# A change to a kernel

A Trainium2 kernel in raw Bass. Each change is traced through the code before it is run; then its result is given, and at the end why.

## The inputs

From the reference program:

~~~python
D_MODEL = 1024
BATCH = 1
SEQ = 512
DEPTH = 1
CHUNK = 64
Q_BLOCK = 128
N_MEM = 256
MIX_WIDTH = D_MODEL
FOX_WIDTH = MIX_WIDTH // 2
HGRN_WIDTH = MIX_WIDTH - FOX_WIDTH
FOX_HEAD_DIM = 64
FOX_HEADS = FOX_WIDTH // FOX_HEAD_DIM
HGRN_KEY_DIM = 128
HGRN_HEADS = HGRN_WIDTH // HGRN_KEY_DIM
HGRN_VAL_DIM = HGRN_WIDTH // HGRN_HEADS
X_HEADS = 4
X_HEAD_DIM = D_MODEL // X_HEADS
D_FF = 4 * D_MODEL
EPS = 1e-6
SPLITS = (FOX_WIDTH, FOX_WIDTH, FOX_WIDTH, FOX_HEADS, HGRN_WIDTH, HGRN_WIDTH, HGRN_WIDTH, HGRN_WIDTH)
IN_COLS = sum(SPLITS)
DEPTH_2 = 2
GRID_W = 64
POOL_WINDOWS = (2, 4, 8, 16)
N_POOL_GROUPS = 4
POOL_GROUP_DIM = D_MODEL // 8
POOL_DIM = N_POOL_GROUPS * POOL_GROUP_DIM
ATT_HEADS = 8
ATT_KV_HEADS = 2
ATT_HEAD_DIM = D_MODEL // 16
ATT_Q_DIM = ATT_HEADS * ATT_HEAD_DIM
ATT_KV_DIM = ATT_KV_HEADS * ATT_HEAD_DIM
ROPE_THETA = 10000.0
EVEN_IN_DIM = POOL_DIM + ATT_Q_DIM + 2 * ATT_KV_DIM
EVEN_MIX_DIM = POOL_DIM + ATT_Q_DIM
MLSTM_HEADS = 8
CONV_K = 5
def setup_inputs(seed=0):
    out = dict(first_inputs(seed))
    for name, value in second_inputs(seed + 1).items():
        if name != "x":
            out[name + "_2"] = value
    return out
def setup_inputs(seed=0):
    import zlib
    import numpy as np
    out = dict(_drawn_inputs(seed))
    spreads = {}
    factors = {'norm_mix_g': 3.332,
     'hgrn_lb_logits': 8.0,
     'hgrn_norm_g': 6.187,
     'norm_x_g': 8.0,
     'norm_mem_g': 8.0,
     'norm_ff_g': 2.985,
     'ev_b_pool_2': 6.106,
     'ev_q_gain_2': 8.0,
     'ev_k_gain_2': 8.0,
     'od_conv_b_2': 25.502}
    for name, (base, spread) in spreads.items():
        noise = np.random.default_rng([zlib.crc32(name.encode()), seed]).standard_normal(out[name].shape)
        drawn = base * np.exp(spread * noise) if base else spread * noise
        out[name] = __import__('jax').numpy.asarray(drawn.astype(out[name].dtype))
    for name, factor in factors.items():
        out[name] = (out[name] * factor).astype(out[name].dtype)
    return out
~~~

## The kernel

This version passes the check below. Parts that the changes do not touch are left out, as marked.

~~~python
from contextlib import ExitStack
import numpy as np
import concourse.bass as bass
from concourse import mybir
F32 = mybir.dt.float32
F32R = mybir.dt.float32r
BF16 = mybir.dt.bfloat16
U32 = mybir.dt.uint32
ALU = mybir.AluOpType
ACT = mybir.ActivationFunctionType
AX = mybir.AxisListType.X
P = 128
D = 1024
S = 512
KC = D // P
TB = S // P
M_MEM = 256
EPS = 1e-6
UC = 256
FF1 = 4096
FF2 = 2816
FOX_H, FOX_D = 8, 64
# ... lines 23 to 32 left out
V_MIX, V_X, V_MEM, V_FF, V_FINAL, V_LB, V_HG, V_BPOOL, V_SPOOL, V_CW, V_CB, V_QG, V_KG = (
# ... lines 34 to 37 left out
    def add(w, k0, kc, c0, cols, blocks=2):
# ... lines 39 to 92 left out
UNITS, AT = plan()
N_UNITS = len(UNITS)
BLOCK0 = [sum(u[5] for u in UNITS[:n]) for n in range(N_UNITS + 1)]
# ... lines 96 to 110 left out
V_FILL = (BLOCK0[AT["od_in"][0] + 10], BLOCK0[AT["od_in"][0] + 13])
def bank(b):
    if FOX_FILL[0] <= b < FOX_FILL[1]:
        return 2 + b % 2
    return 4 + b % 2 if V_FILL[0] <= b < V_FILL[1] else b % 4
def last_in_bank(b):
# ... lines 117 to 123 stand in the diff
    _q += _count
ATT = {
    "fox": dict(heads=FOX_H, step0=0, pv0=0, pvh=1, q0=Q0["mix"], col0=0),
    "cross": dict(heads=X_H, step0=32, pv0=8, pvh=2, q0=Q0["x_att"], col0=0),
    "grid": dict(heads=GA_H, step0=48, pv0=16, pvh=1, q0=Q0["ev_mix"], col0=4),
# ... lines 129 to 131 left out
NORMS = {n: i for i, n in enumerate(("mix", "x", "ff1", "ev", "ff2_0", "od", "ff2_1"))}
# ... lines 133 to 139 left out
def head_banks(h, d):
    return {(6, 1): (4, 5), (7, 1): (2, 3)}.get((h, d), (6, 7))
ADA_RING = 4
QUAD = 4
QROWS = P // QUAD
# ... lines 145 to 158 stand in the diff
    n = AT[name][0]
    return n, starts[starts.index(n) + 1]
def add(i, count):
    return count if i is None else i + count
HALVED = range(AT["xkv"][0], AT["xo"][0])
# ... lines 164 to 170 left out
def bass_block_pair(nc, a, out):
# ... lines 172 to 179 left out
    raw = [place(f"raw{i}", [P, KC, UC], F32)[0] for i in range(2)]
    wH = [place(f"wH{i}", [P, KC, UC], F32R)[0] for i in range(2)]
    wL = [place(f"wL{i}", [P, KC, UC], F32R)[0] for i in range(2)]
    xT = place("xT", [P, KC, S], F32)[0]
    hnH, HN = place("hnH", [P, KC, S], F32R)
    hnL = place("hnL", [P, KC, S], F32R)[0]
    uH, UHOFF = place("uH", [P, KC, S], F32R)
    uL, ULOFF = place("uL", [P, KC, S], F32R)
# ... lines 188 to 190 left out
    cols = place("cols", [P, P], F32)[0]
# ... lines 192 to 200 left out
    R, ROFF = [], []
# ... lines 202 to 210 left out
    ssum, SSOFF = place("ssum", [P, S], F32)
    gsum, GSOFF = place("gsum", [P, S], F32)
    AR = top[0]
    assert BASE + AR + 57600 <= 229344, AR
    ident = cst[:, C_IDENT, :]
# ... lines 216 to 222 left out
    lbt = small[:, 24:40]
    condq = adab[:, 96:96 + D // QROWS]
# ... lines 225 to 244 left out
    vrow = place("vrow", [P, P], F32, AR + 16384)[0]
# ... lines 246 to 255 left out
    qe = [place(f"qe{o}", [P, S], F32R, AR + 2048 * o)[0] for o in range(4)]
    qd = [place(f"qd{o}", [P, S], F32R, AR + 8192 + 2048 * o)[0] for o in range(4)]
    ke = [place(f"ke{o}", [P, S], F32R, UHOFF + 2048 * o)[0] for o in range(4)]
    kdd = [place(f"kdd{o}", [P, S], F32R, SQOFF[0] if o == 3 else ULOFF + 2048 * o)[0] for o in range(4)]
# ... lines 260 to 354 left out
    with ExitStack() as ctx:
        pairs = [ctx.enter_context(nc.psum_tensor(f"ps{i}", [P, 2, S], F32)) for i in range(4)]
        ps = [pairs[i // 2][:, i % 2, :] for i in range(8)]
# ... lines 358 to 364 left out
        def sem(name):
            return ctx.enter_context(nc.semaphore(name))
        raw_in = [sem(f"raw_in{i}") for i in range(2)]
        w_hi, w_lo = sem("w_hi"), sem("w_lo")
        blk_done = sem("blk_done")
        blk_taken = sem("blk_taken")
        op_t, op_hi, op_lo, odd_lo = sem("op_t"), sem("op_hi"), sem("op_lo"), sem("odd_lo")
        sq_done, sq_added, sum_done, root_done, inv_done, bc_done = (
# ... lines 373 to 378 stand in the diff
        gstep = sem("gstep")
        sc_done, mx_done, ex_done, pn_done, tp_done, pt_done, pv_done = (
            sem("sc_done"), sem("mx_done"), sem("ex_done"), sem("pn_done"), sem("tp_done"), sem("pt_done"), sem("pv_done"))
        f_hi = sem("f_hi")
        f_l, f_rows, rows_out, f_bc = sem("f_l"), sem("f_rows"), sem("rows_out"), [sem(f"f_bc{i}") for i in range(2)]
# ... lines 384 to 415 left out
        def weight_view(name):
            if "." in name:
                name, layer = name.split(".")
                w = a[name][int(layer)]
            else:
                w = a[name][0]
            return w.rearrange("(k p) n -> p k n", p=P)
        @block.sync
        def _(sp):
            def load(n, value=None, src=None):
                w, k0, kc, c0, c, _ = UNITS[n]
                if n in HALVED:
                    wv = weight_view(w)
                    sp.wait_ge(w_lo, halves(n - 1) - 1)
                    sp.dma_start(raw[n % 2][:, 0:kc // 2, 0:c], wv[:, k0:k0 + kc // 2, c0:c0 + c]).then_inc(raw_first[n % 2], 16)
                    sp.wait_ge(w_lo, halves(n - 1))
                    sp.dma_start(raw[n % 2][:, kc // 2:kc, 0:c], wv[:, k0 + kc // 2:k0 + kc, c0:c0 + c]).then_inc(raw_in[n % 2], 16)
                    return
                if n >= 2:
                    sp.wait_ge(w_lo, halves((n if value is None else value) - 1))
                if src is None:
                    src = weight_view(w)[:, k0:k0 + kc, c0:c0 + c]
                sp.dma_start(raw[n % 2][:, 0:kc, 0:c], src).then_inc(raw_in[n % 2], 16)
            def loads(first, last):
                for n in range(first, last):
                    load(n)
            sp.dma_start(cst[:, 0:1, :], a["const"][0:1].rearrange("c p m -> p c m")).then_inc(cst_in, 16)
            sp.dma_start(vrow[V_MIX:V_MIX + 8, :], a["norm_mix_g"].rearrange(
# ... lines 444 to 450 stand in the diff
                if h >= 2:
                    sp.wait_ge(mx_done, TB * (h - 1))
                sp.dma_start(fbc[h % 2][:], frows[h:h + 1, :].to_broadcast([P, S])).then_inc(f_bc[h % 2], 16)
            loads(1, FOX_UNIT + 2)
# ... lines 455 to 459 left out
            for h in range(2, FOX_H):
                load(FOX_UNIT + h)
# ... lines 462 to 470 left out
            sp.wait_ge(op_lo, Q0["mix"] + 8)
            for mb in range(2):
                sp.dma_start(mtok[:, mb, :], a["mem"][0, mb * P:(mb + 1) * P, :]).then_inc(mem_in, 16)
# ... lines 474 to 485 left out
            sp.wait_ge(op_lo, Q0["x_att"] + 8)
# ... lines 487 to 527 left out
            sp.wait_ge(op_lo, Q0["ev_mix"] + 8)
# ... lines 529 to 533 left out
            sp.wait_ge(op_lo, Q0["od_norm"] + 8)
# ... lines 535 to 564 left out
        def _(pool):
# ... lines 566 to 577 left out
            def odd_lows(name, hi, lo, shifted=True):
                q0 = Q0[name + "_norm"]
                for j in ODD:
                    pool.wait_ge(op_hi, q0 + j + 1)
                    src = R[j // 2 % 2][:] if shifted else norm_tile(j)
# ... lines 583 to 649 left out
            for grp, w in enumerate(WINDOWS):
# ... lines 651 to 653 left out
                src, half = pu[:, grp, :], 1
                for lev in range(grp + 1):
# ... lines 656 to 661 left out
                    src, half = dst[:], 2 * half
# ... lines 663 to 728 left out
        def _(act):
            acts = [0]
            def chain(ins):
                acts[0] += 1
                ins.then_inc(astep, 1)
                act.wait_ge(astep, acts[0])
            def high(n, i=None, du=0, db=0):
                if n >= N_UNITS:
                    return
                _, _, kc, _, c, _ = UNITS[n]
                if n in HALVED:
                    act.wait_ge(raw_first[n % 2], 16 * ((n - HALVED[0]) // 2 + 1))
                act.wait_ge(raw_in[n % 2], add(None if i is None else i * (8 * du), 16 * (n // 2 + 1)))
                if n >= 2:
                    act.wait_ge(blk_done, add(None if i is None else i * db, BLOCK0[n - 1]))
                nc.scalar.activation(wH[n % 2][:, 0:kc, 0:c], raw[n % 2][:, 0:kc, 0:c], ACT.Copy).then_inc(w_hi, 1)
            def squares(name, b, js, gain=None):
                for j in js:
                    act.wait_ge(blk_taken, TAKEN[b + j + 1])
                    for g in range(1 if gain is None else 2):
# ... lines 749 to 754 left out
                        scale = gain(j) if g else 1.0
                        nc.scalar.activation(sq[q % 2][:], xT[:, j, :], ACT.Square, scale=scale).then_inc(sq_done, 1)
            def highs_and_squares(n, name, b, first=0, gain=None, raw=None):
                def raw_highs(js):
                    if raw is not None:
                        q0, dst, scale = raw
# ... lines 761 to 795 left out
            def shared_highs(name, unit, shift=None, to=hnH):
                odd0 = len(ODD) * SHARED.index(name)
                for j in range(KC):
                    tq[0] += 1
                    src, bias, ready = norm_tile(j), None if shift is None else shift(j), (op_t, tq[0])
                    if j in ODD and shift is not None:
# ... lines 802 to 805 left out
                        src, bias, ready = R[j // 2 % 2][:], None, (op_t, tq[0])
# ... lines 807 to 865 left out
            def grid_attention(beside):
                step0 = ATT["grid"]["step0"]
                ns = GA_H * TB
                for s in range(ns + 10):
# ... lines 870 to 885 left out
                    if s - 1 in SUMS_STEP:
# ... lines 887 to 890 left out
                        nc.scalar.activation(gsc[:], ps[SUMS_BANK[o]][:], ACT.Copy).then_inc(g_sc, 1)
                    if s in beside:
                        beside[s]()
                    if s >= 16 and s % 8 == 0:
                        o = s // 8 - 2
                        act.wait_ge(g_out, o + 1)
                        nc.scalar.activation(uH[:, 4 + o, :], gout[:], ACT.Copy).then_inc(op_hi, 1)
# ... lines 898 to 900 left out
            def fox_attention():
                ns = FOX_H * TB
                for s in range(ns + 7):
                    t = s - 3
                    if 0 <= t < ns:
# ... lines 906 to 909 left out
                        nc.scalar.activation(probs(t // TB, t % TB), ps[6 + t % 2][:, 0:w].rearrange("p (b t) -> p b t", t=P),
                                             ACT.Copy).then_inc(pt_done, 1)
# ... lines 912 to 926 left out
                    if s == 27:
                        act.wait_ge(blk_taken, TAKEN[FOX_FILL[0] + 12])
                        nc.scalar.activation(gq[:], gq[:], ACT.Silu).then_inc(h_act, 1)
                        nc.scalar.activation(gg[:], gg[:], ACT.Silu).then_inc(h_act, 1)
                        nc.scalar.preload_act_table_set("natural_log_exp_and_others")
                    if s == 29:
                        act.wait_ge(h_in, 16)
                        nc.scalar.activation(hsum[:], hraw[:], ACT.Copy).then_inc(h_cast, 1)
                    if s >= ns:
                        first_decays(s - ns)
                    for o in outputs("fox", s - 5):
                        act.wait_ge(pv_done, 2 * o + 2)
                        nc.scalar.activation(uH[:, o, :], ps[o % 2][:], ACT.Copy).then_inc(op_hi, 1)
            def decays_high(h):
# ... lines 941 to 943 left out
                nc.scalar.activation(lnH[h % 2][:], ps[4][:].rearrange("p (c d) -> p c d", c=TB), ACT.Copy).then_inc(h_lh, 1)
            def decay(h, g):
                act.wait_ge(h_x, 9 * h + g + 1)
                if g == 0:
                    if h >= 2:
                        act.wait_ge(h_pl, 8 * (h - 1))
                    else:
                        act.wait_ge(blk_done, FOX_FILL[1])
                if g == 4 and h >= 2:
                    act.wait_ge(h_st, 3 * (h - 1))
                if g < 8:
                    to = dd[h % 2][:, 4 * (g // 4):4 * (g // 4) + 4, g % 4 * P:(g % 4 + 1) * P]
                    src = ps[4 + (g + 1) % 2][:].rearrange("p (l t) -> p l t", l=4)
                else:
                    if h:
                        act.wait_ge(h_kd, h)
                    to, src = ed[:], ps[5][:]
                nc.scalar.activation(to, src, ACT.Exp).then_inc(h_e, 1)
# ... lines 962 to 970 left out
            for name, r0, count in rows:
                src = a[name]
                nd = len(src.shape)
                flat = {1: "a -> a", 2: "a b -> (a b)", 3: "a b c -> (a b c)"}[nd]
                src = src if nd == 1 else src.rearrange(flat)
                act.dma_start(vrow[r0:r0 + count, :], src.rearrange("(r m) -> r m", m=P)).then_inc(vec_in, 16)
            for name, r0 in (("ev_q_gain_2", V_QG), ("ev_k_gain_2", V_KG)):
                for half in range(2):
                    act.dma_start(vrow[r0:r0 + 1, half * 64:half * 64 + 64], a[name][0:1, :]).then_inc(vec_in, 16)
# ... lines 980 to 982 left out
            act.dma_start(fbias[0:8, :], a["fox_f_bias"].rearrange("a b -> b a")).then_inc(vec_in, 16)
            act.dma_start(gbias[96:128, :], a["od_gate_b_2"].rearrange("a b -> b a")).then_inc(vec_in, 16)
            act.wait_ge(setup_d, 1)
            nc.scalar.activation(warm, eps, ACT.Sqrt)
# ... lines 987 to 1020 stand in the diff
                    act.wait_ge(blk_taken, TAKEN[BLOCK0[5]])
                    chain(nc.scalar.activation(frow[1][:], fz[:], ACT.Abs))
                    chain(nc.scalar.activation(frow[1][:], frow[1][:], ACT.Exp, scale=-1.0))
                    nc.scalar.activation(frow[1][:], frow[1][:], ACT.Ln, bias=ones[0:FOX_H, 0:1]).then_inc(f_l, 1)
            fox_attention()
            for h in range(HG_H):
                if h == 0:
                    high(AT["out"][0] + 1)
# ... lines 1029 to 1032 left out
                if h:
                    act.wait_ge(h_o, h)
                    nc.scalar.activation(ho[:, h - 1, :], ps[head_bank(h - 1)][:], ACT.Copy).then_inc(h_os, 1)
# ... lines 1036 to 1038 left out
                nc.scalar.activation(kdT[:], ps[6][:, 0:384].rearrange("p (c d) -> p c d", c=3), ACT.Copy).then_inc(h_kts, 1)
# ... lines 1040 to 1044 left out
            for h in range(HG_H):
                if h == HG_H - 1:
                    act.wait_ge(h_o, HG_H)
                    nc.scalar.activation(ho[:, HG_H - 1, :], ps[head_bank(HG_H - 1)][:], ACT.Copy).then_inc(h_os, 1)
# ... lines 1049 to 1052 left out
            nc.scalar.activation(hstat[:, 0:16], ps[4][:, 0:16], ACT.Sqrt, bias=eps, scale=1.0 / P).then_inc(h_rs, 1)
# ... lines 1054 to 1061 left out
            nc.scalar.activation(mstat[:, 4:6], mstat[:, 0:2], ACT.Sqrt, bias=eps, scale=1.0 / D).then_inc(m_root, 1)
# ... lines 1063 to 1091 left out
            def first_unit():
                for c in range(2):
                    act.wait_ge(blk_taken, t0 + c + 1)
                    act.wait_ge(op_lo, Q0["ff1_norm"] + KC)
                    nc.scalar.activation(T[(q0 + c) % 2][:], R[c][:], ACT.Square).then_inc(relu_done, 1)
                for c in range(2):
                    act.wait_ge(relu_done, c + 1)
                    nc.scalar.activation(hnH[:, c, :], T[(q0 + c) % 2][:], ACT.Copy).then_inc(op_hi, 1)
            def squared_relu(i, last=False, first=0):
                for u in range(first, 8):
                    if u < 4:
                        for c in range(2):
                            act.wait_ge(blk_done, i * 16 + (b0 + 2 * u + c + 1))
                            act.wait_ge(blk_taken, i * 16 + (t0 + 2 * u + c - 1))
                            nc.scalar.activation(R[c][:], ps[(b0 + 2 * u + c) % 4][:], ACT.Relu).then_inc(relu_done, 1)
# ... lines 1107 to 1110 left out
                    if u < 4:
                        for c in range(2):
                            act.wait_ge(blk_taken, i * 16 + (t0 + 2 * u + c + 1))
                            nc.scalar.activation(hnH[:, 2 * u + c, :], T[(q0 + c) % 2][:], ACT.Copy).then_inc(op_hi, 1)
# ... lines 1115 to 1119 left out
            highs_and_squares(n0 + 28, "ev", b0 + 56, 1, lambda j: cols[:, V_FINAL + j:V_FINAL + j + 1],
                              raw=(Q0["ev_raw"], uH, lambda j: gm[:, j:j + 1]))
# ... lines 1122 to 1161 left out
            def pool_high(j):
# ... lines 1163 to 1166 left out
                nc.scalar.activation(T[j % 2][:], ps[3 * (j % 2)][:], ACT.Identity, bias=cols[:, V_BPOOL + j:V_BPOOL + j + 1],
                                     scale=cols[:, V_SPOOL + j:V_SPOOL + j + 1]).then_inc(op_t, 1)
# ... lines 1169 to 1308 left out
        def _(dve):
            steps = [0]
            def chain(ins):
                steps[0] += 1
                ins.then_inc(dstep, 1)
                dve.wait_ge(dstep, steps[0])
# ... lines 1315 to 1326 left out
            def residual_and_sums(b, name, gate=None, twice=False, raw=None, beside={}):
                def raw_low(j):
                    if raw is not None:
                        q0, dstH, dstL, scale = raw
                        dve.wait_ge(op_hi, q0 + j + 1)
                        nc.vector.scalar_tensor_tensor(out=dstL[:, j, :], in0=xT[:, j, :], scalar=scale(j),
                                                       in1=dstH[:, j, :].bitcast(F32), op0=ALU.mult, op1=ALU.subtract).then_inc(op_lo, 1)
# ... lines 1334 to 1353 left out
            def inverse_root(name):
                if NORMS[name]:
                    dve.wait_ge(root_done, NORMS[name] + 1)
                    dve.wait_ge(bc_done, NORMS[name])
                else:
                    dve.wait_ge(astep, SQUARES_ACT)
                mean = (ps[6][:, 0:4] if NORMS[name] else msq, 1.0 / D)
                chain(nc.vector.tensor_scalar(nt1, *mean, EPS, ALU.mult, ALU.add))
                dve.wait_ge(root_done, NORMS[name] + 1)
                chain(nc.vector.reciprocal(rootinv, root))
                newton(rootinv, nt1, nt2).then_inc(inv_done, 1)
# ... lines 1365 to 1447 left out
            def cross_attention():
# ... lines 1449 to 1451 left out
                for s in range(ns + 9):
                    t = s - 4
                    if 0 <= t < ns:
# ... lines 1455 to 1459 left out
                        nc.vector.tensor_tensor(xpL[h % 2][:, :, ts], ps[6 + (step0 + t) % 2][:, 0:M_MEM].rearrange("p (j t) -> p j t", j=2),
                                                xpH[h % 2][:, :, ts].bitcast(F32), ALU.subtract).then_inc(x_pl, 1)
# ... lines 1462 to 1475 left out
            def grid_attention(beside):
                step0 = ATT["grid"]["step0"]
                ns = GA_H * TB
                for s in range(ns + 10):
                    t = s - 4
                    if 0 <= t < ns:
# ... lines 1482 to 1488 left out
                        nc.vector.tensor_tensor(gpL[h % 2][:, :, ts], ps[6 + (step0 + t) % 2][:].rearrange("p (j t) -> p j t", j=TB),
                                                gpH[h % 2][:, :, ts].bitcast(F32), ALU.subtract).then_inc(g_pl, 1)
# ... lines 1491 to 1503 left out
                    if s >= 15 and s % 8 == 7:
# ... lines 1505 to 1507 left out
                        if o:
                            dve.wait_ge(op_lo, Q0["ev_mix"] + MIX_OUT[o - 1] + 1)
# ... lines 1510 to 1513 left out
            def fox_attention(beside):
                ns = FOX_H * TB
                for s in range(ns + 8):
                    if s < ns:
# ... lines 1518 to 1522 left out
                        chain(nc.vector.tensor_tensor_reduce(fpr[m][:, 0:w], ps[4 + s % 2][:, 0:w], fbc[h % 2][:, 0:w], 1.0, -3.0e38,
                                                             ALU.subtract, ALU.max, nmraw[:, m:m + 1]))
# ... lines 1525 to 1531 left out
                    for o in outputs("fox", s - 6):
                        low_op(Q0["mix"] + o, uL[:, o, :], ps[o % 2][:], uH[:, o, :])
            nc.vector.memset(eps, EPS).then_inc(setup_d, 1)
            for tb in range(SQUARES_DVE):
# ... lines 1536 to 1555 stand in the diff
            dve.wait_ge(vec_cols, 3)
            dve.wait_ge(csts_in, 32)
            nc.vector.tensor_copy(identb[:], ident).then_inc(setup_d, 1)
            nc.vector.tensor_copy(causalb[:], cst[:, C_CAUSAL, :]).then_inc(setup_d, 1)
            dve.sem_inc(ada_acc, ADA_RING)
            dve.sem_inc(mod_done, 1)
            l0, l1 = cols[:, V_LB:V_LB + 4], cols[:, V_LB + 4:V_LB + 8]
            chain(nc.vector.tensor_tensor(lbt[:, 8:12], l0, l1, ALU.max))
            chain(nc.vector.tensor_tensor(lbt[:, 0:4], l0, lbt[:, 8:12], ALU.subtract))
            chain(nc.vector.tensor_tensor(lbt[:, 4:8], l1, lbt[:, 8:12], ALU.subtract))
            assert steps[0] == LB_SHIFTED
            dve.wait_ge(setup, 2)
            chain(nc.vector.memset(quarter, 0.0))
            for g in range(QUAD):
                chain(nc.vector.memset(quarter[g * QROWS:(g + 1) * QROWS, g:g + 1], 1.0))
            chain(nc.vector.tensor_tensor(lbt[:, 0:4], lbt[:, 8:12], lbt[:, 12:16], ALU.add))
            chain(nc.vector.reciprocal(lbt[:, 4:8], lbt[:, 0:4]))
            chain(nc.vector.tensor_tensor(lb, lbt[:, 8:12], lbt[:, 4:8], ALU.mult))
# ... lines 1574 to 1580 stand in the diff
                    ins = nc.vector.scalar_tensor_tensor(out=dst, in0=ps[o][half, :], scalar=FOX_D ** -0.5, in1=high.bitcast(F32),
                                                         op0=ALU.mult, op1=ALU.subtract)
                ins.then_inc(blk_taken, 1)
            for o in range(4):
                dve.wait_ge(f_hi, 4 + o + 1)
                nc.vector.tensor_copy(ke[o][64:128, :], ps[o][0:64, :])
                nc.vector.tensor_copy(kdd[o][0:64, :], ps[o][64:128, :])
                for rows in (slice(0, 64), slice(64, 128)):
                    nc.vector.tensor_tensor(kle[o][rows, :], ps[o][0:64, :], ke[o][0:64, :].bitcast(F32), ALU.subtract)
                    ins = nc.vector.tensor_tensor(kld[o][rows, :], ps[o][64:128, :], kdd[o][64:128, :].bitcast(F32), ALU.subtract)
# ... lines 1591 to 1597 left out
            dve.wait_ge(blk_done, b + 9)
# ... lines 1599 to 1624 left out
            def decays_low(h):
# ... lines 1626 to 1628 left out
                nc.vector.tensor_tensor(lnL[h % 2][:], ps[4][:].rearrange("p (c d) -> p c d", c=TB), lnH[h % 2][:].bitcast(F32),
                                        ALU.subtract).then_inc(h_ll, 1)
# ... lines 1631 to 1875 left out
            first = (evq[:, HEAD_ORDER[0], :], evf[:])
# ... lines 1877 to 2017 left out
            def convolution(j):
                for k in range(CONV_K):
                    tap = cols[:, V_CW + 8 * k + j:V_CW + 8 * k + j + 1]
                    src = cz[:, j, k:k + S]
# ... lines 2022 to 2046 left out
            def take_values(bb, u, half):
                dve.wait_ge(blk_done, bb + 1)
                for tb in range(2):
                    src = ps[bank(bb)][:, tb * UC:(tb + 1) * UC].rearrange("p (h v) -> p h v", h=2)
# ... lines 2051 to 2150 left out
        def _(pe):
            def bank_free(b, taken=None, silus=None):
                if b < 4:
                    return
                p = last_in_bank(b)
                if BY_ACT[p]:
                    pe.wait_ge(silu_done, add(silus, SILUS[p + 1]))
                else:
                    pe.wait_ge(blk_taken, add(taken, TAKEN[p + 1]))
# ... lines 2160 to 2164 left out
            def unit_ready(n, units=None):
                pe.wait_ge(w_hi, add(units, n + 1))
                pe.wait_ge(w_lo, add(None if units is None else halves(units), halves(n) + 1))
            def unit_whole(n, units=None):
                pe.wait_ge(w_lo, add(None if units is None else halves(units), halves(n + 1)))
            def feature_unit(n, xh, xl, tokens=S, need=None, i=None, du=0, dt=0, ds=0, beside=None, between=None, whole=False, inside=None):
                units, taken, silus = (None,) * 3 if i is None else (i * du, i * dt, i * ds)
                unit_ready(n, units)
                kc = UNITS[n][2]
                blocks = range(UNITS[n][5])
                def chunk(c, k):
                    cs = slice(c * P, (c + 1) * P)
                    ins = parts(ps[(BLOCK0[n] + c) % 4][:, 0:tokens], (wH[n % 2][:, k, cs], wL[n % 2][:, k, cs]),
                                (xh[:, k, :], xl[:, k, :]), k == 0, k == kc - 1)
                    if k == kc - 1:
                        ins.then_inc(blk_done, 1)
                if need is None:
                    for c in blocks:
                        if c and between is not None:
                            between()
                        bank_free(BLOCK0[n] + c, taken, silus)
                        for k in range(kc):
                            if c == 0 and k == kc // 2:
                                unit_whole(n, units)
                            if inside is not None:
                                inside(c, k)
                            chunk(c, k)
                else:
                    for c in blocks:
                        bank_free(BLOCK0[n] + c, taken, silus)
                    for k in range(kc):
                        if beside is not None:
                            beside(k)
                        pe.wait_ge(op_lo if whole else op_hi, need(k))
                        if k == kc // 2:
                            unit_whole(n, units)
                        for c in blocks:
                            cs = slice(c * P, (c + 1) * P)
                            for w in (wH, wL):
                                nc.tensor.matmul(ps[(BLOCK0[n] + c) % 4][:, 0:tokens], w[n % 2][:, k, cs], xh[:, k, :],
                                                 start=w is wH and k == 0, stop=False)
                        pe.wait_ge(op_lo, need(k))
                        for c in blocks:
                            cs = slice(c * P, (c + 1) * P)
                            ins = nc.tensor.matmul(ps[(BLOCK0[n] + c) % 4][:, 0:tokens], wH[n % 2][:, k, cs], xl[:, k, :],
                                                   start=False, stop=k == kc - 1)
                            if k == kc - 1:
                                ins.then_inc(blk_done, 1)
# ... lines 2213 to 2239 left out
            def norm_broadcast(name):
                pe.wait_ge(inv_done, NORMS[name] + 1)
                broadcast(rootinv, 4).then_inc(bc_done, 1)
# ... lines 2243 to 2245 left out
            def chunks_of(q0):
                return lambda k: q0 + k + 1
# ... lines 2248 to 2312 left out
            def cross_attention():
# ... lines 2314 to 2355 left out
                def output_chunk(k):
# ... lines 2357 to 2362 left out
                    pe.wait_ge(op_lo, q0 + k + 1)
                    for cb in range(2):
# ... lines 2365 to 2369 left out
                        if k == KC - 1:
                            ins.then_inc(blk_done, 1)
# ... lines 2372 to 2382 left out
            def grid_scores():
                step0, pv0, q0 = ATT["grid"]["step0"], ATT["grid"]["pv0"], Q0["ev_mix"]
                ns = GA_H * TB
                def scores(s):
                    g, h, i = step0 + s, s // TB, s % TB
                    if s in (0, 1, 3):
                        pe.wait_ge(blk_taken, TAKEN[BLOCK0[AT["ev_in"][0]] + (9 if s == 3 else 8)])
# ... lines 2390 to 2401 left out
            def grid_attention():
# ... lines 2403 to 2414 left out
                def inverse_sums(o):
                    pe.wait_ge(g_sx, o + 1)
                    if o:
                        pe.wait_ge(op_lo, q0 + MIX_POOL[o if o > 1 else 0] + 1)
                    else:
                        pe.wait_ge(blk_taken, TAKEN[BLOCK0[AT["ev_out"][0]]])
# ... lines 2421 to 2423 left out
                def values(h, j):
                    if j == 0:
                        pe.wait_ge(pt_done, step0 + TB * h + TB)
                        pe.wait_ge(g_pl, TB * h + TB)
                        if h == 0:
                            pe.wait_ge(v_row, 1)
                            pe.wait_ge(g_pad, 2)
                            pe.wait_ge(blk_taken, TAKEN[BLOCK0[AT["ev_out"][0]]])
# ... lines 2432 to 2435 left out
                    first, last = h % 2 == 0 and j == 0, h % 2 == 1 and j == TB - 1
# ... lines 2437 to 2441 left out
                for s in range(ns + 7):
# ... lines 2443 to 2446 left out
                    if s in POOL_STEP:
                        pool_product(POOL_STEP.index(s))
                    if s in SUMS_STEP:
                        inverse_sums(SUMS_STEP.index(s))
                    if s >= 7:
                        values((s - 7) // TB, (s - 7) % TB)
            pe.wait_ge(cst_in, 32)
            def chunk_transpose(tb, j):
                ins = nc.tensor.transpose(ps[j][:, tb * P:(tb + 1) * P], xtok[:, tb, j * P:(j + 1) * P], ident)
                if tb == TB - 1:
                    ins.then_inc(x_tr, 1)
# ... lines 2458 to 2490 stand in the diff
                token_unit(n + u, hnH, hnL)
            def recurrence_units():
                for u in range(FOX_UNIT, AT["out"][0]):
                    unit_ready(u)
                    unit_whole(u)
                    for c in range(2):
                        b = BLOCK0[u] + c
                        bank_free(b)
                        for k in range(2 * KC if u >= FOX_UNIT + 6 else KC):
                            w = wH[u % 2], wL[u % 2]
# ... lines 2501 to 2512 left out
                            if last:
                                ins.then_inc(blk_done, 1)
                            if end:
                                yield
            def fox_attention():
# ... lines 2518 to 2520 left out
                for s in range(ns + 4):
# ... lines 2522 to 2541 left out
                    if 0 <= t < ns and t % TB == TB - 1:
# ... lines 2543 to 2545 left out
                        if h % 2 == 0 and h >= 4:
                            pe.wait_ge(op_lo, Q0["mix"] + h // 2 - 1)
# ... lines 2548 to 3001 left out
    half = np.arange(P) // 64
# ... lines 3003 to 3054 left out
~~~

## The check

Each version is built for the chip and then run in the instruction-level simulator with its race detector on. The run must end, and the outputs must be finite and agree with the reference within bounds. A version can fail by a data race, a semaphore race, a deadlock, NaN or inf, wrong values, a read of memory that it has not written, or a refusal by the build. The simulator fills memory that was never written with NaN and refuses most reads of bytes that still belong to an earlier tile.

## Change 1, to the kernel above

~~~diff
--- before.py
+++ after.py
@@ -117,7 +117,7 @@
     return b - 2 if FOX_FILL[0] <= b < FOX_FILL[1] or V_FILL[0] + 2 <= b < V_FILL[1] else b - 4
 Q0 = {}
 _q = 0
-for _name, _count in (("mix_norm", 8), ("mix", 8), ("mem", 8), ("x_norm", 8), ("x_att", 8), ("ff1_raw", 8), ("ff1_norm", 8),
+for _name, _count in (("mix_raw", 8), ("mix_norm", 8), ("mix", 8), ("mem", 8), ("x_norm", 8), ("x_att", 8), ("ff1_raw", 8), ("ff1_norm", 8),
                       ("ff1_u", 32), ("ev_raw", 8), ("ev_norm", 8), ("ev_mix", 8), ("ff2_0_raw", 8), ("ff2_0_norm", 8), ("ff2_0_u", 22),
                       ("od_raw", 8), ("od_norm", 8), ("od_mix", 8), ("ff2_1_raw", 8), ("ff2_1_norm", 8), ("ff2_1_u", 22)):
     Q0[_name] = _q
@@ -145,14 +145,15 @@
 ADA_GROUP = (8, 12)
 GA_SCALE = 64 ** -0.5
 HEAD_ORDER = (4, 0, 1, 2, 3)
-X_ORDER = (4, 5, 0, 1, 2, 3, 6, 7)
-X_VECTOR = 4
+X_ORDER = (0, 1, 2, 3, 4, 5, 6, 7)
+X_VECTOR = (0, 1, 4)
+X_SCALAR = (2, 3, 5, 6, 7)
 SUM_BANK = (4, 5, 6, 4, 5)
 ROPE_BANK = (7, 6, 7, 4, 5)
 DUP_BANK = (6, 7)
 SQUARES_ACT = 1
 SQUARES_DVE = 3
-LB_SHIFTED = 7 + SQUARES_DVE
+LB_SHIFTED = 8 + SQUARES_DVE
 POOL_STEPS = sum(g + 2 for g in range(len(WINDOWS)))
 def ranges(name):
     starts = sorted(v[0] for v in AT.values())
@@ -373,6 +374,7 @@
             sem("sq_done"), sem("sq_added"), sem("sum_done"), sem("root_done"), sem("inv_done"), sem("bc_done"))
         cst_in, csts_in, csts_late, x_in, vec_in, vec_tr, vec_cols = sem("cst_in"), sem("csts_in"), sem("csts_late"), [sem(f"x_in{i}") for i in range(TB)], sem("vec_in"), sem("vec_tr"), sem("vec_cols")
         x_tr, x_cols, x_last = sem("x_tr"), sem("x_cols"), sem("x_last")
+        first_half, q_scaled = sem("first_half"), sem("q_scaled")
         setup, setup_d = sem("setup"), sem("setup_d")
         dstep = sem("dstep")
         astep = sem("astep")
@@ -444,7 +446,9 @@
                 "a b -> (a b)" if len(a["norm_mix_g"].shape) == 2 else "a -> a").rearrange("(r m) -> r m", m=P)).then_inc(cst_in, 16)
             for tb in range(TB):
                 sp.dma_start(xtok[:, tb, :], a["x"][0, tb * P:(tb + 1) * P, :]).then_inc(x_in[tb], 16)
-            load(0)
+            first = weight_view("w_in")[:, 0:KC, UNITS[0][3]:UNITS[0][3] + UC]
+            sp.dma_start(raw[0][:, 0:KC // 2, :], first[:, 0:KC // 2, :]).then_inc(first_half, 16)
+            sp.dma_start(raw[0][:, KC // 2:KC, :], first[:, KC // 2:KC, :]).then_inc(raw_in[0], 16)
             sp.dma_start(cst[:, 1:2, :], a["const"][1:2].rearrange("c p m -> p c m")).then_inc(csts_in, 16)
             sp.dma_start(cst[:, C_GSEL:, :], a["const"][C_GSEL:].rearrange("c p m -> p c m")).then_inc(csts_in, 16)
             def gates_everywhere(h):
@@ -987,34 +991,56 @@
             for tb in range(TB - SQUARES_ACT, TB):
                 act.wait_ge(x_in[tb], 16)
                 chain(nc.scalar.activation(xdump[:], xtok[:, tb, :], ACT.Square, accum_out=msq[:, tb:tb + 1]))
+            def raw_high(j):
+                if j < 2:
+                    act.wait_ge(x_cols, j + 1)
+                    src = xT[:, j, :]
+                else:
+                    act.wait_ge(x_tr, j + 1)
+                    src = ps[j][:]
+                nc.scalar.activation(uH[:, j, :], src, ACT.Identity, scale=cols[:, V_MIX + j:V_MIX + j + 1]).then_inc(op_hi, 1)
+            def token_copy(j):
+                nc.scalar.activation(xT[:, j, :], ps[j][:], ACT.Copy).then_inc(x_last, 1)
+            act.wait_ge(vec_cols, 1)
+            raw_high(0)
             act.wait_ge(dstep, SQUARES_DVE)
             nc.scalar.activation(root, msq, ACT.Sqrt, bias=eps, scale=1.0 / D).then_inc(root_done, 1)
-            def token_copy(x):
-                act.wait_ge(x_tr, x + 1)
-                nc.scalar.activation(xT[:, X_ORDER[x], :], ps[X_ORDER[x]][:], ACT.Copy).then_inc(x_last, 1)
-            token_copy(X_VECTOR)
+            act.wait_ge(first_half, 16)
+            chain(nc.scalar.activation(wH[0][:, 0:KC // 2, :], raw[0][:, 0:KC // 2, :], ACT.Copy))
+            for j in range(1, 4):
+                raw_high(j)
             act.wait_ge(raw_in[0], 16)
-            chain(nc.scalar.activation(wH[0][:, 0:KC // 2, :], raw[0][:, 0:KC // 2, :], ACT.Copy))
             nc.scalar.activation(wH[0][:, KC // 2:KC, :], raw[0][:, KC // 2:KC, :], ACT.Copy).then_inc(w_hi, 1)
+            for j in range(4, KC):
+                raw_high(j)
+            token_copy(2)
+            token_copy(3)
             for j in range(KC):
                 norm_high(Q0["mix_norm"], j)
-                if X_VECTOR + 1 + j < KC:
-                    token_copy(X_VECTOR + 1 + j)
-            high(1)
-            act.wait_ge(vec_cols, 3)
-            nc.scalar.activation(condq, condq, ACT.Silu).then_inc(setup, 1)
-            act.wait_ge(dstep, LB_SHIFTED)
-            nc.scalar.activation(lbt[:, 8:16], lbt[:, 0:8], ACT.Exp).then_inc(setup, 1)
+                if j == 0:
+                    high(1)
+                if 1 <= j <= 3:
+                    token_copy(X_SCALAR[j + 1])
             def heads_high(x):
                 o, scale = x % 4, FOX_D ** -0.5 if x < 4 else 1.0
-                act.wait_ge(blk_done, x + 1)
-                nc.scalar.activation((qe, ke)[x // 4][o][0:64, :], ps[x % 4][0:64, :], ACT.Copy, scale=scale)
-                nc.scalar.activation((qd, kdd)[x // 4][o][64:128, :], ps[x % 4][64:128, :], ACT.Copy, scale=scale).then_inc(f_hi, 1)
+                if x < 2:
+                    act.wait_ge(q_scaled, x + 1)
+                    src = R[x]
+                else:
+                    act.wait_ge(blk_done, x + 1)
+                    src = ps[x % 4]
+                nc.scalar.activation((qe, ke)[x // 4][o][0:64, :], src[0:64, :], ACT.Copy, scale=scale)
+                nc.scalar.activation((qd, kdd)[x // 4][o][64:128, :], src[64:128, :], ACT.Copy, scale=scale).then_inc(f_hi, 1)
             for u in range(FOX_UNIT):
                 if u:
                     high(u + 1)
                 if 1 <= u <= 4:
                     heads_high(2 * u - 1)
+                if u == 1:
+                    act.wait_ge(vec_cols, 3)
+                    nc.scalar.activation(condq, condq, ACT.Silu).then_inc(setup, 1)
+                    act.wait_ge(dstep, LB_SHIFTED)
+                    nc.scalar.activation(lbt[:, 8:16], lbt[:, 0:8], ACT.Exp).then_inc(setup, 1)
                 if u < 4:
                     heads_high(2 * u)
                 if u == 5:
@@ -1536,20 +1562,39 @@
                 dve.wait_ge(x_in[tb], 16)
                 chain(nc.vector.tensor_tensor_reduce(ydump[:], xtok[:, tb, :], xtok[:, tb, :], 1.0, 0.0,
                                                      ALU.mult, ALU.add, msq[:, tb:tb + 1]))
-            for x, j in enumerate(X_ORDER[:X_VECTOR]):
-                dve.wait_ge(x_tr, x + 1)
+            dve.wait_ge(vec_tr, 1)
+            nc.vector.tensor_copy(cols[:, V_MIX:V_MIX + 8], ps[7][:, 3 * P:3 * P + 8]).then_inc(vec_cols, 1)
+            dve.wait_ge(vec_cols, 1)
+            for j in X_VECTOR[:2]:
+                dve.wait_ge(x_tr, j + 1)
                 nc.vector.tensor_copy(xT[:, j, :], ps[j][:]).then_inc(x_cols, 1)
-                if x == 1:
-                    inverse_root("mix")
-                    dve.wait_ge(vec_tr, 1)
-                    nc.vector.tensor_copy(cols[:, V_MIX:V_MIX + 8], ps[5][:, V_MIX:V_MIX + 8]).then_inc(vec_cols, 1)
-            dve.wait_ge(x_cols, X_VECTOR)
-            dve.wait_ge(vec_cols, 1)
+            def raw_low(j):
+                dve.wait_ge(op_hi, Q0["mix_raw"] + j + 1)
+                nc.vector.scalar_tensor_tensor(out=uL[:, j, :], in0=xT[:, j, :] if j < 2 else ps[j][:], scalar=cols[:, V_MIX + j:V_MIX + j + 1],
+                                               in1=uH[:, j, :].bitcast(F32), op0=ALU.mult, op1=ALU.subtract).then_inc(op_lo, 1)
+            dve.wait_ge(x_cols, 2)
+            raw_low(0)
+            inverse_root("mix")
+            dve.wait_ge(x_tr, X_VECTOR[2] + 1)
+            nc.vector.tensor_copy(xT[:, X_VECTOR[2], :], ps[X_VECTOR[2]][:]).then_inc(x_cols, 1)
+            for j in range(1, KC):
+                raw_low(j)
+            dve.wait_ge(x_cols, 3)
             for x, _ in enumerate(normed_steps("mix", col(V_MIX), Q0["mix_norm"])):
-                if x == 0:
-                    dve.wait_ge(x_last, 2)
-                if x == 1:
-                    dve.wait_ge(x_last, 4)
+                if x < 3:
+                    dve.wait_ge(x_last, (2, 3, 5)[x])
+            chain(nc.vector.tensor_copy(ssum[:], ps[4][:]))
+            for c in range(2):
+                dve.wait_ge(blk_done, c + 1)
+                nc.vector.tensor_tensor(R[c][:], ps[c][:], ssum[:], ALU.mult).then_inc(q_scaled, 1)
+                dve.wait_ge(q_scaled, c + 1)
+                dve.sem_inc(blk_taken, 1)
+            for o in range(2):
+                dve.wait_ge(f_hi, o + 1)
+                for dst, half in ((qe[o][64:128, :], slice(0, 64)), (qd[o][0:64, :], slice(64, 128))):
+                    high = (qe, qd)[half.start // 64][o][half, :]
+                    nc.vector.scalar_tensor_tensor(out=dst, in0=R[o][half, :], scalar=FOX_D ** -0.5, in1=high.bitcast(F32),
+                                                   op0=ALU.mult, op1=ALU.subtract)
             dve.wait_ge(vec_tr, 3)
             nc.vector.tensor_copy(cols[:, V_MIX + 8:V_ROWS], ps[5][:, V_MIX + 8:V_ROWS]).then_inc(vec_cols, 1)
             nc.vector.tensor_copy(adab[:], ps[5][:, 128:256]).then_inc(vec_cols, 1)
@@ -1574,7 +1619,7 @@
             chain(nc.vector.tensor_scalar(omlb, lb, -1.0, 1.0, ALU.mult, ALU.add))
             chain(nc.vector.tensor_scalar(small[:, 148:149], cols[:, V_QG:V_QG + 1], GA_SCALE, None, ALU.mult))
             n, b = AT["in"]
-            for o in range(4):
+            for o in range(2, 4):
                 dve.wait_ge(f_hi, o + 1)
                 for dst, half in ((qe[o][64:128, :], slice(0, 64)), (qd[o][0:64, :], slice(64, 128))):
                     high = (qe, qd)[half.start // 64][o][half, :]
@@ -2458,33 +2503,57 @@
             for tb in range(TB):
                 pe.wait_ge(x_in[tb], 16)
                 for j in X_ORDER:
+                    if tb == TB - 1 and j == X_ORDER[-1]:
+                        pe.wait_ge(vec_cols, 1)
                     chunk_transpose(tb, j)
+                if tb == TB - 2:
+                    nc.tensor.transpose(ps[7][:, 3 * P:3 * P + 8], vrow[V_MIX:V_MIX + 8, :], ident[0:8, 0:8]).then_inc(vec_tr, 1)
+            n = AT["in"][0]
+            raw0, norm0 = Q0["mix_raw"], Q0["mix_norm"]
+            def first_parts(u, w, x, k, start=False, stop=False):
+                for c in range(2):
+                    ins = nc.tensor.matmul(ps[(BLOCK0[n + u] + c) % 4][:], w[u][:, k, c * P:(c + 1) * P], x[:, k, :], start=start, stop=stop)
+                    if stop:
+                        ins.then_inc(blk_done, 1)
             pe.wait_ge(x_cols, 2)
-            nc.tensor.transpose(ps[5][:, 0:8], vrow[V_MIX:V_MIX + 8, :], ident[0:8, 0:8]).then_inc(vec_tr, 1)
-            norm_broadcast("mix")
+            pe.wait_ge(astep, SQUARES_ACT + 1)
+            for k in range(KC):
+                if k == KC // 2:
+                    pe.wait_ge(w_hi, n + 1)
+                pe.wait_ge(op_hi, raw0 + k + 1)
+                first_parts(0, wH, uH, k, start=k == 0)
+                pe.wait_ge(op_lo, raw0 + k + 1)
+                first_parts(0, wH, uL, k)
+                if k == 5:
+                    pe.wait_ge(x_cols, 3)
+                    norm_broadcast("mix")
+            unit_ready(n)
+            for k in range(KC):
+                if k == KC // 2:
+                    unit_whole(n)
+                first_parts(0, wL, uH, k, stop=k == KC - 1)
+            pe.wait_ge(x_last, 2)
+            pe.wait_ge(w_hi, n + 2)
+            for k in range(KC // 2):
+                pe.wait_ge(op_hi, norm0 + k + 1)
+                first_parts(1, wH, hnH, k, start=k == 0)
+                pe.wait_ge(op_lo, norm0 + k + 1)
+                first_parts(1, wH, hnL, k)
+            unit_ready(n + 1)
+            for k in range(KC // 2):
+                first_parts(1, wL, hnH, k)
+            unit_whole(n + 1)
+            for k in range(KC // 2, KC):
+                pe.wait_ge(op_hi, norm0 + k + 1)
+                first_parts(1, wH, hnH, k)
+                first_parts(1, wL, hnH, k)
+                pe.wait_ge(op_lo, norm0 + k + 1)
+                first_parts(1, wH, hnL, k, stop=k == KC - 1)
+            pe.wait_ge(x_last, 3)
             pe.wait_ge(vec_in, 16 * 18)
-            pe.wait_ge(vec_cols, 1)
             nc.tensor.transpose(ps[5][:, 0:V_ROWS], vrow[0:V_ROWS, :], ident[0:V_ROWS, 0:V_ROWS]).then_inc(vec_tr, 1)
             nc.tensor.transpose(ps[5][:, 128:256], brow[:], ident).then_inc(vec_tr, 1)
             pe.sem_inc(ada_mm, 2)
-            pe.wait_ge(x_cols, X_VECTOR)
-            n = AT["in"][0]
-            feature_unit(n, hnH, hnL, need=chunks_of(Q0["mix_norm"]))
-            pe.wait_ge(w_hi, n + 2)
-            for c in range(2):
-                bank_free(BLOCK0[n + 1] + c)
-                for k in range(KC):
-                    for x in (hnH, hnL):
-                        nc.tensor.matmul(ps[(BLOCK0[n + 1] + c) % 4][:], wH[(n + 1) % 2][:, k, c * P:(c + 1) * P], x[:, k, :],
-                                         start=k == 0 and x is hnH, stop=False)
-            unit_ready(n + 1)
-            for c in range(2):
-                for k in range(KC):
-                    if c == 0 and k == KC // 2:
-                        unit_whole(n + 1)
-                    ins = nc.tensor.matmul(ps[(BLOCK0[n + 1] + c) % 4][:], wL[(n + 1) % 2][:, k, c * P:(c + 1) * P], hnH[:, k, :],
-                                           start=False, stop=k == KC - 1)
-                ins.then_inc(blk_done, 1)
             for u in range(2, 5):
                 feature_unit(n + u, hnH, hnL)
             for u in range(5, FOX_UNIT):
~~~

### Trace

1. Hunks in order:
- Q0 gains `("mix_raw", 8)` in front, so every later base rises by 8.
- X_ORDER becomes natural, X_VECTOR=(0,1,4), X_SCALAR=(2,3,5,6,7), LB_SHIFTED=8+3=11.
- Semaphores `first_half` and `q_scaled` are added.
- SP splits unit 0's load into two DMAs.
- ACT gains `raw_high` (uH, op_hi), reorders the copies, `high(1)` and the setup activations, and reads R for q blocks 0 and 1.
- DVE takes `cols` from ps[7], writes uL by `raw_low`, copies ssum from ps[4], scales ps[0] and ps[1] into R, and does two of the q lows early.
- PE moves the norm_mix transpose into ps[7] and hand-writes units 0 and 1.

2. Counters. op_hi: raw_high 0..7 give 1..8 and norm_high gives 9..16. op_lo has the same shape, with all eight raw lows issued on DVE before the normed steps. Printed users go through `Q0[...]`. dstep: three squares, inverse_root's chains, one new chain (`tensor_copy(ssum...)`), three lbt chains. One chain added, 10 to 11, so the assert holds. astep: the square gives 1 and the first weight half gives 2; PE waits `SQUARES_ACT + 1` = 2. Correct.

3. ps[7] is shared by `ps[7][:, 3 * P:3 * P + 8]` and chunk 7's tb=3 columns. The vector transpose follows the whole tb=2 pass. DVE waits vec_tr 1, reads, and increments vec_cols. PE waits `vec_cols, 1` before tb=3, j=7, and in between writes only ps[0..6]. vrow and ident are covered by `cst_in, 32` (two DMAs). DVE needs only x_in before that read, so there is no cycle.

4. Unit 0's weights. raw[0] first half: `first_half, 16`, then the chained copy. Second half: `raw_in[0], 16`, then w_hi. PE reads wH chunks 0..3 after astep 2 and chunks 4..7 after w_hi 1. raw_in[0] still gains 16, so later counts of `16 * (n // 2 + 1)` hold. wL is read after `unit_ready` and `unit_whole`. The engine making wL is left out; any producer waiting on w_hi 1 is also behind first_half, because ACT waited for both.

5. Do unit 0's matmuls overwrite banks still being read? They write ps[0] and ps[1]. The readers there are the two DVE copies (x_cols 2, awaited); raw_high and raw_low use xT for j<2. Unit 1 writes ps[2] and ps[3]: raw lows 2 and 3 are behind op_lo, and token_copy(2),(3) are behind `x_last, 2`. The broadcast into ps[4] sits at k=5, after op_hi 6 and op_lo 6 (raw 4 done) and x_cols 3. The ps[5] transposes wait `x_last, 3`, which is token_copy(5). No bank is overwritten early.

6. Could ACT and DVE read one bank at once? token_copy(2) carries no wait against raw_low(2), and DVE's copy of ps[4] none against raw_high(4). The Trainium skill's PSUM page says reads against reads collide too. For ps[2], ACT has raw_high(3), a weight half and raw_high 4..7 in between, while raw_low(2) needs only op_hi 3. For ps[4], DVE copies after inverse_root while ACT converts a weight half and does raw highs 1..3. The overlap looks unlikely in time, and both are reads, so no data changes hands unordered. This remains a residual risk.

7. Deadlock in the normed steps? After x=2 DVE waits x_last 5, which needs token_copy(7) after norm_high(3), hence tile 3. The generator is left out. The earlier version waited x_last 4 after x=1, which needed norm_high(2), hence tile 2 produced by the second yield. So the generator runs at least one tile ahead or in pairs; tile 3 is then out by the third yield. xT chunks: 2 and 3 are awaited after x=0, 5 after x=1, 6 and 7 after x=2, and 4 by x_cols 3. Both readings are consistent, with no cycle.

8. Rest of the wait chain. PE k=5 needs inv_done; DVE's inverse_root needs root_done, issued on ACT after raw_high(0), which needs x_cols 1. Then raw_low(1) needs raw_high(1), which needs first_half. No loop back to PE. After the normed steps DVE waits blk_done 1 and 2, then f_hi 1 and 2. ACT reaches heads_high(1) after high(2), which needs blk_done 2 and raw_in. vec_cols 3 on ACT comes after PE's transposes and DVE's copies, before heads_high(2). DVE's `setup, 2` is met there, before `f_hi` 3 is needed. PE's unit 2 needs blk_taken 1, unit 3 needs 3. All proceed.

9. blk_taken total: two `dve.sem_inc` plus two from the shortened loop, still four, in order on DVE. Each sem_inc follows `q_scaled, c + 1`, so the ps[c] read has completed.

10. Values. Unit 0 accumulates wH·uH + wH·uL + wL·uH over eight chunks, with start only at the first and stop at the last. The per-token inverse root is applied afterwards from ssum, a copy of the ps[4] broadcast, which commutes with the contraction over features. Unit 1: k<4 has three products in two loops, k≥4 has three in one loop. Complete.

11. DVE same-engine hazards: cols awaits vec_cols 1, xT awaits x_cols 2 and 3, ssum is chained, R awaits q_scaled. The Trainium skill says the DRAIN does not make such reads safe; each has its semaphore. The q lows read R[o][half] and qe/qd[o][half], which start in the same quadrant. raw_low has one PSUM input, as allowed.

12. Overlays: ke lies on uH and kdd[0] to kdd[2] on uL; ke and kdd are written after blk_done 5, later than unit 0's last read of uH and uL. The places of xtok, the dumps, brow and R are left out. uH chunk j is written only after chunk j's transposes are complete, and the squares are done by then.

13. Forecast: a pass. The riskiest new access is PE's broadcast into ps[4] among raw reads, closed by `pe.wait_ge(op_lo, raw0 + k + 1)` at k=5 together with `x_cols, 3`. Remaining doubt lies in hidden overlays and the two unordered read pairs of step 6.

Verdict before the run: it passes the check (chance of passing: 73 in 100).

### Result

The version failed with a data race.

~~~text
PsumBankConflict: PSUM bank conflict (core 0): DVE READ(ps2) and the earlier Activation READ(ps2) both use PSUM bank 4, partitions 0-31, and nothing orders them: the earlier instruction is Activation instruction #28 and engine DVE is only synchronized with Activation instructions through #22.
Prior Instruction I-2041 : ACT Activation wait:S[x_tr]>=5 out=[dt.float32r@uH_58_set+2048:[[4096, 128], [1, 512]]] in=[dt.float32@ps2_set:[[1024, 128], [1, 512]], 0, dt.float32@cols_63_set+4:[[128, 128], [1, 1]], 0] func=ActivationFunctionType.Identity  update:S[op_hi]++1
Current Instruction I-4239 : DVE TensorCopy wait:S[x_tr]>=5 out=[dt.float32@xT_55_set+2048:[[4096, 128], [1, 512]]] in=[dt.float32@ps2_set:[[1024, 128], [1, 512]]]  update:S[x_cols]++1
~~~

## Trying a fix

Step 6 found it: DVE's TensorCopy of ps[4] (bank 4) has no order against `raw_high(4)`, Activation #28, with DVE synchronized only through #22. The repair must order this pair and, likewise, each `token_copy(j)` after `raw_low(j)`; every required count already exists.

~~~diff
--- before.py
+++ after.py
@@ -1001,4 +1001,5 @@
                 nc.scalar.activation(uH[:, j, :], src, ACT.Identity, scale=cols[:, V_MIX + j:V_MIX + j + 1]).then_inc(op_hi, 1)
             def token_copy(j):
+                act.wait_ge(op_lo, Q0["mix_raw"] + j + 1)
                 nc.scalar.activation(xT[:, j, :], ps[j][:], ACT.Copy).then_inc(x_last, 1)
             act.wait_ge(vec_cols, 1)
@@ -1576,8 +1577,8 @@
             raw_low(0)
             inverse_root("mix")
-            dve.wait_ge(x_tr, X_VECTOR[2] + 1)
-            nc.vector.tensor_copy(xT[:, X_VECTOR[2], :], ps[X_VECTOR[2]][:]).then_inc(x_cols, 1)
             for j in range(1, KC):
                 raw_low(j)
+                if j == X_VECTOR[2]:
+                    nc.vector.tensor_copy(xT[:, j, :], ps[j][:]).then_inc(x_cols, 1)
             dve.wait_ge(x_cols, 3)
             for x, _ in enumerate(normed_steps("mix", col(V_MIX), Q0["mix_norm"])):
~~~

DVE's copy of ps[4] now follows `raw_low(4)`, whose wait for op_hi 5 covers `raw_high(4)`. The added op_lo wait puts each token copy behind its raw low. ACT has issued all raw highs before its first token copy, so no cycle arises, and no count changes. PE still gets x_cols 3 for the broadcast. Left-out overlays, chiefly of R, uH and uL, and the unseen normed steps may hide a second fault. Chance of passing: 77 in 100.

The patched version passed the check.

The pass confirms that both hunks together remove the report; neither was tested alone, and the patched version was not run on a chip. It cures the fault, giving up the DVE copy's place ahead of `raw_low(1)`. The cause says "each `token_copy(j)`" must be ordered: printed lines show that need for 2 and 3 only. For 5, 6 and 7, `norm_high` comes first and likely orders them already, which rests on left-out lines.

## Why change 1 failed

The rule that decides the case is that two engines' accesses to one bank and quadrant must be ordered, reads included; it comes from the Trainium skill's PSUM page. Before the change each chunk had one reader: DVE for 4, 5, 0 and 1, ACT for the rest.

On a chip, overlapping reads raise `PSUM_COLLISION`, status 1004, and mostly return wrong data. This kernel on a chip: not run.

The trace in hindsight. Step 6 had the pair and cited the rule that reads collide, then left it as a residual risk with "The overlap looks unlikely in time, and both are reads, so no data changes hands unordered." An estimate of timing stood in for an ordering edge. The estimate also put DVE's copy before `raw_high(4)`, while the message lists the ACT read as the earlier. The printed waits fix neither order.

Step 6's other pair, `token_copy(2)` against `raw_low(2)`, was set aside the same way, and `token_copy(3)` against `raw_low(3)` was not named. The message reports neither; the patched version orders both with `act.wait_ge(op_lo, Q0["mix_raw"] + j + 1)`.

Step 13 then called the ps[4] broadcast the riskiest access, although its waits close it, and forecast a pass with the two read pairs kept only as remaining doubt.

To carry over. When a change gives a PSUM bank and quadrant a second reader on another engine, look for a chain of waits, direct or through other engines, that puts one read's completion before the other read; a shared wait on the TensorE producer does not order the two, and reads against reads count.
